# Rescheduling across engines: PE warm-up length, probability transposes placed among the GLA score matmuls, the final square-sum fold moved to GpSimd, and a weight-split reorder on VectorE

A Trainium2 kernel in raw Bass, reviewed for correctness before it was run.

## The reference

~~~python
import jax, jax.numpy as jnp
from jax import lax
import numpy as np
D_MODEL = 1024
BATCH = 1
SEQ = 256
DEPTH = 2
CHUNK = 64
WINDOW = 128
WINDOW_CHUNKS = WINDOW // CHUNK
EPS = 1e-6
NEG_INF = -1e30
N_Q_HEADS = 8
N_KV_HEADS = 2
HEAD_DIM = 64
ATTN_WIDTH = N_Q_HEADS * HEAD_DIM
KV_WIDTH = N_KV_HEADS * HEAD_DIM
GLA_HEADS = 4
GLA_WIDTH = D_MODEL - ATTN_WIDTH
GLA_HEAD_V = GLA_WIDTH // GLA_HEADS
GLA_KEY_WIDTH = GLA_WIDTH // 2
GLA_HEAD_K = GLA_KEY_WIDTH // GLA_HEADS
GATE_RANK = 16
GATE_TAU = 16.0
D_FF = 2816
IN_COLS = ATTN_WIDTH + 2 * KV_WIDTH + 2 * GLA_KEY_WIDTH + GLA_WIDTH + GATE_RANK + GLA_WIDTH
kernel_name = "hymba_swa_sink_gla_macaron"
def rmsnorm(x, g):
    xf = x.astype(jnp.float32)
    y = xf * lax.rsqrt(jnp.mean(xf * xf, axis=-1, keepdims=True) + EPS)
    return (y * g.astype(jnp.float32)).astype(x.dtype)
def swiglu(x, w_gate, w_up, w_down):
    a = jnp.einsum('bsd,df->bsf', x, w_gate)
    u = jnp.einsum('bsd,df->bsf', x, w_up)
    return jnp.einsum('bsf,fd->bsd', jax.nn.silu(a) * u, w_down)
def alibi_slopes(n_heads):
    return jnp.exp2(-8.0 * jnp.arange(1, n_heads + 1, dtype=jnp.float32) / n_heads)
def sliding_window_attention(q, k, v, sinks):
    B, S = q.shape[0], q.shape[1]
    nc = S // CHUNK
    grp = N_Q_HEADS // N_KV_HEADS
    qc = q.reshape(B, nc, CHUNK, N_KV_HEADS, grp, HEAD_DIM)
    kc = k.reshape(B, nc, CHUNK, N_KV_HEADS, HEAD_DIM)
    vc = v.reshape(B, nc, CHUNK, N_KV_HEADS, HEAD_DIM)
    def shift(t, w):
        return jnp.pad(t, ((0, 0), (w, 0), (0, 0), (0, 0), (0, 0)))[:, :nc]
    kw = jnp.concatenate([shift(kc, w) for w in range(WINDOW_CHUNKS - 1, -1, -1)], axis=2)
    vw = jnp.concatenate([shift(vc, w) for w in range(WINDOW_CHUNKS - 1, -1, -1)], axis=2)
    scores = jnp.einsum('bnqhgd,bnkhd->bnhgqk', qc, kw,
                        preferred_element_type=jnp.float32) * (HEAD_DIM ** -0.5)
    qpos = (WINDOW_CHUNKS - 1) * CHUNK + jnp.arange(CHUNK)
    kpos = jnp.arange(WINDOW_CHUNKS * CHUNK)
    dist = jnp.abs(qpos[:, None] - kpos[None, :]).astype(jnp.float32)
    slopes = alibi_slopes(N_Q_HEADS).reshape(N_KV_HEADS, grp)
    bias = -slopes[:, :, None, None] * dist
    src_chunk = jnp.arange(nc)[:, None] - (WINDOW_CHUNKS - 1) + (kpos // CHUNK)[None, :]
    valid = (src_chunk >= 0)[None, :, None, None, None, :]
    scores = jnp.where(valid, scores + bias, NEG_INF)
    sink = jnp.broadcast_to(sinks.astype(jnp.float32).reshape(1, 1, N_KV_HEADS, grp, 1, 1),
                            scores.shape[:-1] + (1,))
    probs = jax.nn.softmax(jnp.concatenate([scores, sink], axis=-1), axis=-1)[..., :-1]
    out = jnp.einsum('bnhgqk,bnkhd->bnqhgd', probs.astype(v.dtype), vw)
    return out.reshape(B, S, N_Q_HEADS * HEAD_DIM)
def gla_chunked(q, k, v, log_a):
    B, S = q.shape[0], q.shape[1]
    nc = S // CHUNK
    f32 = jnp.float32
    q = q.astype(f32).reshape(B, nc, CHUNK, GLA_HEADS, GLA_HEAD_K) * (GLA_HEAD_K ** -0.5)
    k = k.astype(f32).reshape(B, nc, CHUNK, GLA_HEADS, GLA_HEAD_K)
    v = v.astype(f32).reshape(B, nc, CHUNK, GLA_HEADS, GLA_HEAD_V)
    la = log_a.astype(f32).reshape(B, nc, CHUNK, GLA_HEADS, GLA_HEAD_K)
    b = lax.cumsum(la, axis=2)
    b_last = b[:, :, -1]
    q_e = q * jnp.exp(b)
    k_e = k * jnp.exp(-b)
    k_end = k * jnp.exp(b_last[:, :, None] - b)
    causal = jnp.tril(jnp.ones((CHUNK, CHUNK), dtype=bool))
    attn = jnp.where(causal, jnp.einsum('bnihd,bnjhd->bnhij', q_e, k_e), 0.0)
    o_intra = jnp.einsum('bnhij,bnjhv->bnihv', attn, v)
    chunk_upd = jnp.einsum('bnjhd,bnjhv->bnhdv', k_end, v)
    chunk_decay = jnp.exp(b_last)
    def step(state, inp):
        dec, upd = inp
        return dec[..., None] * state + upd, state
    init = jnp.zeros((B, GLA_HEADS, GLA_HEAD_K, GLA_HEAD_V), f32)
    _, s_before = lax.scan(step, init, (jnp.swapaxes(chunk_decay, 0, 1), jnp.swapaxes(chunk_upd, 0, 1)))
    s_before = jnp.swapaxes(s_before, 0, 1)
    o_inter = jnp.einsum('bnihd,bnhdv->bnihv', q_e, s_before)
    return (o_intra + o_inter).reshape(B, S, GLA_HEADS, GLA_HEAD_V)
def hybrid_mixer(h, w_in, attn_sinks, attn_out_norm, gla_gate_up, gla_gate_bias, gla_out_norm, w_out):
    B, S, _ = h.shape
    proj = jnp.einsum('bsd,dc->bsc', h, w_in)
    sizes = [ATTN_WIDTH, KV_WIDTH, KV_WIDTH, GLA_KEY_WIDTH, GLA_KEY_WIDTH, GLA_WIDTH, GATE_RANK, GLA_WIDTH]
    cuts = np.cumsum(sizes)[:-1].tolist()
    q_a, k_a, v_a, q_g, k_g, v_g, gate_lr, r_g = jnp.split(proj, cuts, axis=-1)
    attn = sliding_window_attention(q_a.reshape(B, S, N_Q_HEADS, HEAD_DIM),
                                    k_a.reshape(B, S, N_KV_HEADS, HEAD_DIM),
                                    v_a.reshape(B, S, N_KV_HEADS, HEAD_DIM), attn_sinks)
    attn = rmsnorm(attn, attn_out_norm)
    gate_logit = jnp.einsum('bsr,rk->bsk', gate_lr, gla_gate_up) + gla_gate_bias
    log_a = jax.nn.log_sigmoid(gate_logit.astype(jnp.float32)) / GATE_TAU
    o = gla_chunked(q_g.reshape(B, S, GLA_HEADS, GLA_HEAD_K),
                    k_g.reshape(B, S, GLA_HEADS, GLA_HEAD_K),
                    v_g.reshape(B, S, GLA_HEADS, GLA_HEAD_V),
                    log_a.reshape(B, S, GLA_HEADS, GLA_HEAD_K))
    o = rmsnorm(o, gla_out_norm) * jax.nn.silu(r_g.astype(jnp.float32).reshape(B, S, GLA_HEADS, GLA_HEAD_V))
    gla = o.reshape(B, S, GLA_WIDTH).astype(h.dtype)
    mixed = jnp.concatenate([attn, gla], axis=-1)
    return jnp.einsum('bsc,cd->bsd', mixed, w_out)
def setup_inputs(seed: int = 0) -> dict:
    key = jax.random.key(seed)
    ks = jax.random.split(key, 24)
    nrm = lambda k, shape, scale: jax.random.normal(k, shape, jnp.float32) * scale
    gain = lambda k, shape: 1.0 + 0.02 * jax.random.normal(k, shape, jnp.float32)
    L, D, F = DEPTH, D_MODEL, D_FF
    return {
        "x": jax.random.normal(ks[0], (BATCH, SEQ, D), jnp.float32),
        "ffn1_norm": gain(ks[1], (L, D)),
        "ffn1_w_gate": nrm(ks[2], (L, D, F), D ** -0.5),
        "ffn1_w_up": nrm(ks[3], (L, D, F), D ** -0.5),
        "ffn1_w_down": nrm(ks[4], (L, F, D), F ** -0.5),
        "mix_norm": gain(ks[5], (L, D)),
        "w_in": nrm(ks[6], (L, D, IN_COLS), D ** -0.5),
        "attn_sinks": nrm(ks[7], (L, N_Q_HEADS), 0.5),
        "attn_out_norm": gain(ks[8], (L, ATTN_WIDTH)),
        "gla_gate_up": nrm(ks[9], (L, GATE_RANK, GLA_KEY_WIDTH), GATE_RANK ** -0.5),
        "gla_gate_bias": nrm(ks[10], (L, GLA_KEY_WIDTH), 0.1),
        "gla_out_norm": gain(ks[11], (L, GLA_HEAD_V)),
        "w_out": nrm(ks[12], (L, D, D), D ** -0.5),
        "ffn2_norm": gain(ks[13], (L, D)),
        "ffn2_w_gate": nrm(ks[14], (L, D, F), D ** -0.5),
        "ffn2_w_up": nrm(ks[15], (L, D, F), D ** -0.5),
        "ffn2_w_down": nrm(ks[16], (L, F, D), F ** -0.5),
        "final_norm": gain(ks[17], (D,)),
    }
def reference(x, ffn1_norm, ffn1_w_gate, ffn1_w_up, ffn1_w_down, mix_norm, w_in, attn_sinks,
              attn_out_norm, gla_gate_up, gla_gate_bias, gla_out_norm, w_out, ffn2_norm,
              ffn2_w_gate, ffn2_w_up, ffn2_w_down, final_norm):
    for l in range(DEPTH):
        x = x + 0.5 * swiglu(rmsnorm(x, ffn1_norm[l]), ffn1_w_gate[l], ffn1_w_up[l], ffn1_w_down[l])
        x = x + hybrid_mixer(rmsnorm(x, mix_norm[l]), w_in[l], attn_sinks[l], attn_out_norm[l],
                             gla_gate_up[l], gla_gate_bias[l], gla_out_norm[l], w_out[l])
        x = x + 0.5 * swiglu(rmsnorm(x, ffn2_norm[l]), ffn2_w_gate[l], ffn2_w_up[l], ffn2_w_down[l])
    return rmsnorm(x, final_norm)
_drawn_inputs = setup_inputs
def setup_inputs(seed=0):
    import zlib
    import numpy as np
    out = dict(_drawn_inputs(seed))
    spreads = {}
    factors = {'ffn1_norm': 3.634,
     'attn_out_norm': 13.384,
     'gla_gate_bias': 2.728,
     'gla_out_norm': 20.429,
     'ffn2_norm': 6.114,
     'final_norm': 8.248,
     'attn_sinks': 4.845}
    for name, (base, spread) in spreads.items():
        noise = np.random.default_rng([zlib.crc32(name.encode()), seed]).standard_normal(out[name].shape)
        drawn = base * np.exp(spread * noise) if base else spread * noise
        out[name] = __import__('jax').numpy.asarray(drawn.astype(out[name].dtype))
    for name, factor in factors.items():
        out[name] = (out[name] * factor).astype(out[name].dtype)
    return out
~~~

## The kernel before

This version passed the check below.

Parts that the change does not touch are left out, as marked.

~~~python
from contextlib import ExitStack
import concourse.bass as bass
from concourse import mybir
F32 = mybir.dt.float32
F32R = mybir.dt.float32r
I32 = mybir.dt.int32
ALU = mybir.AluOpType
ACT = mybir.ActivationFunctionType
AX = mybir.AxisListType
P = 128
SEQ = 256
D = 1024
DEPTH = 2
KT = D // P
TT = SEQ // P
FF = 2816
UC = 256
GROUPS = FF // UC
FT = UC // P
CHUNK = 64
NCH = SEQ // CHUNK
HEADS = 8
HD = 64
GH = 4
DK = 64
RANK = 16
TAU = 16.0
EPS = 1e-6
SLOT = KT * UC
WIDE = UC + RANK
C_Q, C_K, C_V = 0, 512, 640
C_QG, C_KG, C_VG, C_LR, C_RG = 768, 1024, 1280, 1792, 1808
IN_COLS = 2320
G_MIX, G_FFN2, G_NEXT = 0, KT, 2 * KT
G_ATT = 3 * KT
G_BIAS = G_ATT + 4
G_GLA = G_BIAS + 2
G_SINK = G_GLA + 1
G_UP = G_SINK + HEADS
NPAR = G_UP + 256
SEEN = 320
K_DIST, K_MASK, K_ID = 0, SEEN, SEEN + P
NCST = K_ID + P
FU = 3 * GROUPS
MU = 15
LU = 2 * FU + MU
FFN_TURN = (0, (FU + MU) // 3)
MIX_TURN = FU // 3
TURNS = LU // 3
PIECES = KT // 2
WO_K = [(0,), (1,), (2, 3), (4,), (5,), (6, 7)]
WIDTH = [SLOT, KT * WIDE] + [SLOT] * 7 + [D * len(ks) for ks in WO_K]
(M_KV, M_V1, M_Q0, M_Q1, M_QG, M_KG, M_V0, M_R0, M_R1, M_WO) = range(10)
PAIRED = [M_Q0, M_Q1, M_WO, M_WO + 1, M_WO + 2]
BLOCKS = ((1, 64, 192), (0, 256, 128))
ST = 1
WARM = 20
SETS = 5
RS = 12
MAGIC = float(0x5F3759DF)
def head(s):
    return s // 2 + 4 * (s % 2)
def trunk(nc, xt, par_d, gain0_d, cst_d, fg, fu, fd, w_in, w_out, out):
    ctx = ExitStack()
    with ctx:
        def sb(name, shape, dt=F32):
            return ctx.enter_context(nc.sbuf_tensor(name, shape, dt))
        def sem(name):
            return ctx.enter_context(nc.semaphore(name))
        raw = sb("raw", [P, 3, KT * WIDE])
        whi = sb("whi", [P, 3, KT * WIDE], F32R)
        wlo = sb("wlo", [P, 3, KT * WIDE], F32R)
        resid = sb("resid", [P, KT, SEQ])
        xhi = sb("xhi", [P, KT, SEQ], F32R)
        xlo = sb("xlo", [P, KT, SEQ], F32R)
        sq = sb("sq", [P, KT, SEQ])
        sqsum = sb("sqsum", [P, SEQ])
        sqsum_a = sb("sqsum_a", [P, SEQ])
# ... lines 79 to 114 left out
        S = sb("S", [P, HEADS, 3 * P])
        PT = sb("PT", [P, HEADS, 3 * P])
# ... lines 117 to 120 left out
        L = sb("L", [P, HEADS, 2])
# ... lines 122 to 124 left out
        AT = sb("AT", [P, 8, P])
# ... lines 126 to 129 left out
        ps = [ctx.enter_context(nc.psum_tensor(f"ps{i}", [P, 512], F32)) for i in range(8)]
# ... lines 131 to 160 left out
        xlo_done = sem("xlo_done")
        sq_done = sem("sq_done")
        pool_step = sem("pool_step")
        sqsum_done = sem("sqsum_done")
        ss_done = sem("ss_done")
        rs_step, part_step = sem("rs_step"), sem("part_step")
# ... lines 167 to 170 left out
            sem(n) for n in ("a_done", "silu_done", "u_done", "h_done", "hhi_done", "hlo_done"))
        kv_ev, lr_tok_ev, lr_ps, lr_ev, q_ev = (sem(n) for n in ("kv_ev", "lr_tok_ev", "lr_ps", "lr_ev", "q_ev"))
        vt_ps, va_ev, logit_ps = sem("vt_ps"), sem("va_ev"), sem("logit_ps")
        z_ev, gate_act, lg_done, la_done, b_done, bd_done = (
            sem(n) for n in ("z_ev", "gate_act", "lg_done", "la_done", "b_done", "bd_done"))
        eb_done, enb_done, eend_done = sem("eb_done"), sem("enb_done"), sem("eend_done")
        qg_ev, qe_done, kg_ev, ke_done, kend_done = (
            sem(n) for n in ("qg_ev", "qe_done", "kg_ev", "ke_done", "kend_done"))
        sc_ps, S_ev, max_done, soft_step, nm_done, ds_done = (
            sem(n) for n in ("sc_ps", "S_ev", "max_done", "soft_step", "nm_done", "ds_done"))
        exp_done, es_done, inv_step, pn_done = (
            sem(n) for n in ("exp_done", "es_done", "inv_step", "pn_done"))
        ket_ps, ket_ev, pt_ps, pt_ev, pv_ps, at_ev = (
            sem(n) for n in ("ket_ps", "ket_ev", "pt_ps", "pt_ev", "pv_ps", "at_ev"))
        v_ev, A_ps, A_ev, upd_ps, st_done = (sem(n) for n in ("v_ev", "A_ps", "A_ev", "upd_ps", "st_done"))
        rg_ev, sg_done, o_ps, o_ev, og_done = (sem(n) for n in ("rg_ev", "sg_done", "o_ps", "o_ev", "og_done"))
        asq_done, asum_done, ass_done, adiag_done, rA_ps = (
            sem(n) for n in ("asq_done", "asum_done", "ass_done", "adiag_done", "rA_ps"))
        osq_done, oss_done, odiag_done, rG_ps = (
            sem(n) for n in ("osq_done", "oss_done", "odiag_done", "rG_ps"))
        am_done, mhi_done, mlo_done = sem("am_done"), sem("mhi_done"), sem("mlo_done")
        fin_sum, scaled_done, final_r = sem("fin_sum"), sem("scaled_done"), sem("final_r")
        s_fin, s_out = sem("fin"), sem("stored")
        block = ctx.enter_context(nc.Block())
        @block.sync
        def _(sp):
            def load(slot, turn, src, width, shape):
                sp.wait_ge(lo_done, 3 * turn + slot - 2)
                sp.sem_inc(waits_met, 1)
                dst = raw[:, slot, 0:width]
                if shape:
                    dst = dst.rearrange(*shape[0], **shape[1])
                sp.dma_start(dst, src).then_inc(loaded[slot], 16)
            by_k = (("p (k c) -> p k c",), dict(k=KT))
            by_f = (("p (k c) -> p k c",), dict(k=FT))
            def up_unit(w, l, g):
                return w[bass.ds(l, 1), :, bass.ds(g * UC, UC)].rearrange("a (k p) c -> p (a k) c", p=P)
            def down_unit(w, l, g):
                return w[bass.ds(l, 1), bass.ds(g * UC, UC), :].rearrange("a (k p) c -> p (a k) c", p=P)
            def group0(f, l, turn):
                load(0, turn, up_unit(fg[f], l, 0), SLOT, by_k)
                load(1, turn, up_unit(fu[f], l, 0), SLOT, by_k)
            def group(f, l, g, turn):
# ... lines 214 to 216 left out
            for u, (w, c) in enumerate(((fg[0], 0), (fu[0], 0), (fg[0], UC))):
                pieces = w[0, :, c:c + UC].rearrange("(k p) c -> p k c", p=P)
                for p in range(PIECES):
                    two = slice(2 * p, 2 * p + 2)
                    if u == 0:
                        sp.dma_start(resid[:, two, :], xt[:, two, :]).then_inc(s_x[p], 16)
                    if u == 0 and p == 0:
                        sp.dma_start(gain0[:, :], gain0_d).then_inc(s_gain0, 16)
                    sp.dma_start(raw[:, u, 0:SLOT].rearrange("p (k c) -> p k c", k=KT)[:, two, :],
                                 pieces[:, two, :]).then_inc(s_piece[u][p], 16)
                if u == 1:
                    sp.dma_start(cst[:, :], cst_d).then_inc(s_cst, 16)
            with sp.Fori(0, DEPTH) as l:
                t0 = l * TURNS
                load(0, t0 + 1, up_unit(fu[0], l, 1), SLOT, by_k)
# ... lines 232 to 242 left out
                for i in range(MU):
                    if i in cols:
                        n = WIDTH[i] // KT
                        src, shape = wi[:, :, cols[i]:cols[i] + n], by_k
                    elif i in PAIRED:
                        if i in (M_Q0, M_Q1):
                            c = C_Q + (i - M_Q0) * P
# ... lines 250 to 277 left out
            for m in range(KT // 2):
                sp.wait_ge(s_fin, m + 1)
                sp.dma_start(out[:, 2 * m:2 * m + 2, :], sq[:, 2 * m:2 * m + 2, :]).then_inc(s_out, 16)
            sp.wait_ge(s_out, 16 * (KT // 2))
        @block.tensor
        def _(pe):
# ... lines 284 to 319 left out
            def square_sums(v):
                pe.wait_ge(sqsum_done, v + 1)
                for t in range(TT):
                    last = pe.matmul(ps[3][:, t:t + 1], sqsum[:, t * P:(t + 1) * P], ones[:, 0:1],
# ... lines 324 to 368 left out
            def ffn(f, l):
# ... lines 370 to 391 left out
                finish(2, t + GROUPS - 1, D, [hhi[1][:, i, :] for i in range(FT)],
                       [hlo[1][:, i, :] for i in range(FT)], True)
            def project(i, t, o, between=None):
                slot, turn = i % 3, t + i // 3
                split_ready(slot, turn)
# ... lines 397 to 411 left out
            def scores(s, l):
                j, b, bank = s // 2, HD * (s % 2), 5 + s % 3
                if s >= 3:
                    pe.wait_ge(S_ev, HEADS * l + s - 2)
                for t, a, n in BLOCKS:
                    last_key = (t + 1) * P
# ... lines 418 to 420 left out
                last.then_inc(sc_ps, 1)
            def turn_probs(s, l):
                bank = 5 + s % 3
                pe.wait_ge(pn_done, HEADS * l + s + 1)
                if s < 3:
                    pe.wait_ge(S_ev, HEADS * (l + 1))
                else:
                    pe.wait_ge(pt_ev, HEADS * l + s - 2)
                for b in range(3):
                    last = pe.transpose(ps[bank][:, b * P:(b + 1) * P], S[:, s, b * P:(b + 1) * P], ident)
                last.then_inc(pt_ps, 1)
            def mix(l):
# ... lines 433 to 466 left out
                project_tokens(M_V0, t, [ps[0][:, 0:UC], ps[0][:, UC:2 * UC]])
                for s in range(6, HEADS):
                    scores(s, l)
                pe.wait_ge(qg_ev, ev)
# ... lines 471 to 474 left out
                    for tt in range(TT):
                        last = pe.transpose(ps[4][:, (2 * j + tt) * P:(2 * j + tt + 1) * P],
                                            kend[:, j, tt * P:(tt + 1) * P], ident)
                last.then_inc(ket_ps, 1)
                for s in range(3):
                    turn_probs(s, l)
                pe.wait_ge(ke_done, ev)
                pe.wait_ge(qe_done, ev)
                for h in range(GH):
                    j, b = h // 2, DK * (h % 2)
                    if h == 0:
                        pe.wait_ge(va_ev, ev)
                    if h == 1:
                        pe.wait_ge(ket_ev, ev)
                    for tt in range(TT):
                        c = (2 * j + tt) * P
                        last = pe.matmul(ps[3 + h % 2][:, c:c + P], ke[b:b + DK, j, tt * P:(tt + 1) * P],
                                         qe[b:b + DK, j, tt * P:(tt + 1) * P],
                                         start=True, stop=True, skip_group_check=True)
                    if h >= 2:
                        last.then_inc(A_ps, 1)
                for s in range(3, HEADS):
                    turn_probs(s, l)
                pe.wait_ge(va_ev, ev)
                for j in range(4):
                    bank = (7, 5)[j // 2]
                    pe.wait_ge(pt_ev, HEADS * l + max(2 * j + 2, (6, 7)[j // 2]))
                    for s in (2 * j, 2 * j + 1):
                        b = HD * (s % 2)
                        o = tiles(bank)[b:b + HD, j % 2, :]
                        pe.matmul(o[:, 0:P], va[:, 0, b:b + HD], PT[:, s, 2 * P:3 * P],
                                  start=True, stop=True, skip_group_check=True)
                        pe.matmul(o[:, P:2 * P], va[:, 0, b:b + HD], PT[:, s, 0:P],
                                  start=True, stop=False, skip_group_check=True)
                        last = pe.matmul(o[:, P:2 * P], va[:, 1, b:b + HD], PT[:, s, P:2 * P],
                                         start=False, stop=True, skip_group_check=True)
                    if j % 2:
                        last.then_inc(pv_ps, 1)
                pe.wait_ge(v_ev, 4 * ev)
                pe.wait_ge(pt_ev, HEADS * ev)
                pe.sem_inc(waits_met, 1)
                for c in range(3):
                    if c == 1:
# ... lines 518 to 536 left out
                for h in range(GH):
                    j, b = h // 2, DK * (h % 2)
                    o = tiles(1 + h % 2)[:, h // 2, :]
                    for tt in range(TT):
                        pe.matmul(o[:, tt * P:(tt + 1) * P], vg[:, tt, h * P:(h + 1) * P], AT[:, 4 * (h % 2) + 2 * j + tt, :],
                                  start=(h < 2 and tt == 0), stop=False, skip_group_check=True)
                        for c in (2 * tt, 2 * tt + 1):
                            if c:
# ... lines 545 to 553 left out
                for i in range(M_WO, MU - 1):
# ... lines 555 to 561 left out
                    for n, k in enumerate(ks):
                        for m in range(KT):
                            w_hi, w_lo = weights(slot, n, D, m * P, P)
                            last = three(acc[m // 2][:, m % 2, :], w_hi, w_lo, xhi[:, k, :], xlo[:, k, :],
                                         k == 0 and m % 2 == 0, False)
                        if k == 2:
                            pe.wait_ge(o_ev, 2 * ev)
# ... lines 569 to 573 left out
                    if i == M_WO:
                        pe.wait_ge(rg_ev, 2 * ev)
                        pe.wait_ge(osq_done, 2 * ev)
                        for h in range(GH):
                            for tt in range(TT):
                                last = pe.matmul(ps[0][:, 2 * h + tt:2 * h + tt + 1],
                                                 sq[:, 4 + h, tt * P:(tt + 1) * P], ones[:, 0:1],
                                                 start=True, stop=True, skip_group_check=True)
                        last.then_inc(oss_done, 1)
                pe.wait_ge(mlo_done, 4 * ev)
                i, ks = MU - 1, WO_K[-1]
                finish(i % 3, t + i // 3, D, [xhi[:, k, :] for k in ks], [xlo[:, k, :] for k in ks], True)
            pe.sem_inc(unit_done, ST)
            pe.wait_ge(s_set, 1)
            for _ in range(WARM):
                pe.matmul(ps[3][:, 0:P], ones[:, :], ones[:, :], start=True, stop=True, skip_group_check=True)
            pe.wait_ge(s_set, SETS)
            first_group()
            pe.wait_ge(s_cst, 16)
            with pe.Fori(0, DEPTH) as l:
                ffn(0, l)
                mix(l)
                begin_ffn(l, 3 * l + 2, l * TURNS + FFN_TURN[1])
                ffn(1, l)
                with pe.If(l < DEPTH - 1):
                    begin_ffn(l, 3 * (l + 1), (l + 1) * TURNS)
            for p in range(1, KT // 2):
                if p == 1:
                    pe.wait_ge(fin_sum, 1)
                else:
                    pe.wait_ge(sq_done, 4 * (3 * DEPTH - 1) + p + 1)
                for t in range(TT):
                    for m in (2 * p, 2 * p + 1):
                        last = pe.matmul(ps[3][:, t:t + 1], sq[:, m, t * P:(t + 1) * P], ones[:, 0:1],
                                         start=m == 2 and t == 0, stop=m == KT - 1, skip_group_check=True)
            last.then_inc(ss_done, 1)
            pe.wait_ge(final_r, 1)
            for t in range(TT):
                last = pe.matmul(ps[3][:, 256 + t * P:256 + (t + 1) * P], rs_y[:, t:t + 1].to_broadcast([P, P]), ident,
                                 start=t == 0, stop=True, skip_group_check=True)
            last.then_inc(rb_ps, 1)
        @block.scalar
        def _(act):
            def split_hi(slot, turn, width=SLOT, halves=False):
                act.wait_ge(loaded[slot], 16 * turn)
                act.wait_ge(unit_done, ST + 3 * turn + slot - 2)
                r, h, _ = split_views(slot, width, halves)
                nc.scalar.activation(h, r, ACT.Copy).then_inc(hi_done, 1)
            def first_hi(u, p):
                act.wait_ge(s_piece[u][p], 16 if u else 32)
                c = slice(2 * p * UC, (2 * p + 2) * UC)
                nc.scalar.activation(whi[:, u, c], raw[:, u, c], ACT.Copy
                                     ).then_inc(hi_piece if p < PIECES - 1 else hi_done, 1)
            def gains(v, gain):
                for p in range(KT // 2):
                    act.wait_ge(resid_up, 4 * v + p + 1)
                    for m in (2 * p, 2 * p + 1):
                        nc.scalar.activation(xhi[:, m, :], resid[:, m, :], ACT.Copy,
                                             scale=gain[:, m:m + 1]).then_inc(xhi_done, 1)
                    nc.scalar.activation(sq[:, 2 * p:2 * p + 2, :], resid[:, 2 * p:2 * p + 2, :],
                                         ACT.Square).then_inc(sq_done, 1)
            def silu(n):
                act.wait_ge(a_done, n + 1)
                nc.scalar.activation(s32[:, :, :], a32[:, :, :], ACT.Silu).then_inc(silu_done, 1)
            def h_hi(hb, n, turn=None):
                act.wait_ge(h_done, n + 1)
                if turn is not None:
                    act.wait_ge(unit_done, ST + 3 * turn + 2)
                nc.scalar.activation(hhi[hb][:, :, :], h32[:, :, :], ACT.Copy).then_inc(hhi_done, 1)
# ... lines 643 to 660 left out
            def mix(l):
                t = l * TURNS + MIX_TURN
                ev = l + 1
                def split_mix(i):
                    if i in PAIRED:
                        in_slot = [u for u in PAIRED if u % 3 == i % 3]
# ... lines 667 to 713 left out
                def probs_out(s):
                    act.wait_ge(pt_ps, HEADS * l + s + 1)
                    nc.scalar.copy(PT[:, s, :], ps[5 + s % 3][:, 0:3 * P]).then_inc(pt_ev, 1)
                exps(0)
# ... lines 718 to 762 left out
            for u in (1, 2):
                for p in range(PIECES):
                    first_hi(u, p)
            with act.Fori(0, DEPTH) as l:
                t0 = l * TURNS
                def to_mixer():
# ... lines 769 to 779 left out
                def to_next():
                    with act.If(l < DEPTH - 1):
                        split_hi(0, t0 + TURNS)
                        split_hi(1, t0 + TURNS)
                        gains(3 * l + 3, par[:, G_NEXT:G_NEXT + KT])
                        split_hi(2, t0 + TURNS)
                ffn(1, l, to_next)
            v = 3 * DEPTH
            for p in range(KT // 2):
                act.wait_ge(resid_up, 4 * v + p + 1)
                nc.scalar.activation(sq[:, 2 * p:2 * p + 2, :], resid[:, 2 * p:2 * p + 2, :],
                                     ACT.Square).then_inc(sq_done, 1)
            for m in range(KT):
                nc.scalar.activation(work[:, m, :], resid[:, m, :], ACT.Copy,
                                     scale=par[:, G_NEXT + m:G_NEXT + m + 1]).then_inc(scaled_done, 1)
        @block.vector
        def _(dve):
            def split_lo(slot, turn, width=SLOT, halves=False):
                dve.wait_ge(hi_done, 3 * turn + slot + 1)
                r, h, lo = split_views(slot, width, halves)
                nc.vector.tensor_tensor(lo, r, h.bitcast(F32), ALU.subtract).then_inc(lo_done, 1)
            def gain_lo(v, m, gain):
                dve.wait_ge(xhi_done, KT * v + m + 1)
                nc.vector.scalar_tensor_tensor(out=xlo[:, m, :], in0=resid[:, m, :], scalar=gain[:, m:m + 1],
                                               in1=xhi[:, m, :].bitcast(F32), op0=ALU.mult, op1=ALU.subtract
                                               ).then_inc(xlo_done, 1)
            def first_lo(u, p):
                if p < PIECES - 1:
                    dve.wait_ge(hi_piece, (PIECES - 1) * u + p + 1)
                else:
                    dve.wait_ge(hi_done, u + 1)
                c = slice(2 * p * UC, (2 * p + 2) * UC)
                nc.vector.tensor_tensor(wlo[:, u, c], raw[:, u, c], whi[:, u, c].bitcast(F32), ALU.subtract
                                        ).then_inc(lo_piece if p < PIECES - 1 else lo_done, 1)
            def residual(v, last_unit, scale, gain):
                for p in range(KT // 2):
                    if p < 3:
                        dve.wait_ge(acc_pair, 3 * (v - 1) + p + 1)
                    else:
                        dve.wait_ge(unit_done, ST + last_unit + 1)
                    x = resid[:, 2 * p:2 * p + 2, :]
                    nc.vector.scalar_tensor_tensor(out=x, in0=acc[p], scalar=scale, in1=x,
                                                   op0=ALU.mult, op1=ALU.add).then_inc(resid_up, 1)
                    if gain is None:
                        if p == 2:
                            dve.wait_ge(sq_done, 4 * (v - 1) + 2)
                            nc.vector.tensor_tensor(sq[:, 2:4, :], sq[:, 0:2, :], sq[:, 2:4, :], ALU.add
                                                    ).then_inc(fin_sum, 1)
                    elif p:
                        gain_lo(v, 2 * p - 2, gain)
                        gain_lo(v, 2 * p - 1, gain)
                if gain is not None:
                    gain_lo(v, KT - 2, gain)
                    gain_lo(v, KT - 1, gain)
            def rsqrt(call, sums, n, count):
                base = RS * call
                v, t, a, y = rs_v[:, 0:n], rs_t[:, 0:n], rs_a[:, 0:n], rs_y[:, 0:n]
                def then(k, ins):
                    ins.then_inc(rs_step, 1)
                    dve.wait_ge(rs_step, base + k)
                then(1, nc.vector.tensor_scalar(v, sums, 1.0 / count, EPS, ALU.mult, ALU.add))
                then(2, nc.vector.tensor_scalar(t, v.bitcast(I32), 1, None, ALU.logical_shift_right))
                then(3, nc.vector.tensor_scalar(y.bitcast(I32), t, -1.0, MAGIC, ALU.mult, ALU.add))
                for k in (4, 7, 10):
                    then(k, nc.vector.tensor_tensor(a, y, y, ALU.mult))
                    then(k + 1, nc.vector.scalar_tensor_tensor(out=a, in0=a, scalar=-0.5, in1=v,
                                                               op0=ALU.mult, op1=ALU.mult))
                    then(k + 2, nc.vector.scalar_tensor_tensor(out=y, in0=a, scalar=1.5, in1=y,
                                                               op0=ALU.add, op1=ALU.mult))
            def diagonals(call, n):
                nc.vector.tensor_copy(rs_parts[:, 0:n], rs_y[:, 0:n]).then_inc(part_step, 1)
# ... lines 851 to 903 left out
            def mix(l):
                t = l * TURNS + MIX_TURN
                v = 3 * l + 1
                ev = l + 1
                def split_mix(i):
                    split_lo(i % 3, t + i // 3, WIDTH[i], halves=i in (M_Q0, M_Q1))
                def done(i):
# ... lines 911 to 932 left out
                def biased(s):
                    dve.wait_ge(sc_ps, HEADS * l + s + 1)
                    nc.vector.scalar_tensor_tensor(out=S[:, s, 64:384], in0=dist, scalar=2.0 ** -(head(s) + 1),
                                                   in1=ps[5 + s % 3][:, 64:384], op0=ALU.mult, op1=ALU.add
# ... lines 937 to 943 left out
                for j in range(2):
                    nc.vector.tensor_tensor_scan(bb[:, j, :], keep[:, :], la[:, j, :], 0.0,
                                                 ALU.mult, ALU.add).then_inc(b_done, 1)
                dve.wait_ge(b_done, 2 * ev)
                for j in range(2):
# ... lines 949 to 955 left out
                def maxima(half):
                    h = slice(4 * half, 4 * half + 4)
                    n = 2 * l + half
                    dve.wait_ge(S_ev, HEADS * l + 4 * half + 4)
                    for tt, a, w in BLOCKS:
                        nc.vector.tensor_reduce(mx[:, h, tt:tt + 1], S[:, h, a:a + w], AX.X, ALU.max
# ... lines 962 to 964 left out
                    dve.wait_ge(soft_step, n + 1)
                    nc.vector.tensor_scalar(nm[:, h, :], mx[:, h, :], -1.0, None, ALU.mult).then_inc(nm_done, 1)
                    nc.vector.tensor_tensor(ds[:, h, :], sink[:, h, :], mx[:, h, :], ALU.subtract
                                            ).then_inc(ds_done, 1)
                def normalised(half):
                    h = slice(4 * half, 4 * half + 4)
                    n = 2 * l + half
                    dve.wait_ge(es_done, n + 1)
                    nc.vector.tensor_tensor(Lt[:, h, :], L[:, h, :], es[:, h, :], ALU.add).then_inc(inv_step, 1)
                    dve.wait_ge(inv_step, 2 * n + 1)
                    nc.vector.reciprocal(Li[:, h, :], Lt[:, h, :]).then_inc(inv_step, 1)
# ... lines 976 to 997 left out
                split_mix(8)
                for s in range(6, HEADS):
                    biased(s)
                maxima(1)
                normalised(0)
                split_mix(9)
                normalised(1)
                for b in range(2):
# ... lines 1006 to 1015 left out
                for c in (1, 2):
                    dve.wait_ge(st_done, 5 * l + 2 * c - 1)
                    for j in range(2):
                        new = upd[c][:, j, :]
                        last_token = (c + 1) * CHUNK - 1
                        nc.vector.scalar_tensor_tensor(out=Sta[:, c, j, :], in0=Sta[:, c - 1, j, :],
                                                       scalar=eb[:, j, last_token:last_token + 1], in1=new,
                                                       op0=ALU.mult, op1=ALU.add).then_inc(st_done, 1)
                split_mix(10)
                dve.wait_ge(ass_done, ev)
                rsqrt(5 * l + 2, ps[3][:, 0:TT], TT, 512)
# ... lines 1027 to 1034 left out
                                                           in1=ps[3][:, 256:512], op0=ALU.mult, op1=ALU.mult)
                    e.then_inc(am_done, 1)
                def mixed_lo(b, src):
                    dve.wait_ge(mhi_done, 4 * l + b + 1)
                    nc.vector.tensor_tensor(xlo[:, 2 * b:2 * b + 2, :], src,
                                            xhi[:, 2 * b:2 * b + 2, :].bitcast(F32), ALU.subtract
                                            ).then_inc(mlo_done, 1)
                for b in range(2):
                    mixed_lo(b, at32[:, 2 * b:2 * b + 2, :])
                split_mix(11)
                dve.wait_ge(osq_done, 2 * ev)
                dve.wait_ge(sg_done, 2 * ev)
                nc.vector.scalar_tensor_tensor(out=o32[:, :, :].rearrange("p a b -> p (a b)"),
                                               in0=o32[:, :, :].rearrange("p a b -> p (a b)"),
                                               scalar=par[:, G_GLA:G_GLA + 1],
                                               in1=sg[:, :, :].rearrange("p a b -> p (a b)"),
                                               op0=ALU.mult, op1=ALU.mult).then_inc(og_done, 1)
                dve.wait_ge(oss_done, ev)
                rsqrt(5 * l + 3, ps[0][:, 0:8], 8, P)
                diagonals(5 * l + 3, 8).then_inc(odiag_done, 1)
                split_mix(12)
                split_mix(13)
                dve.wait_ge(og_done, ev)
                dve.wait_ge(rG_ps, ev)
                for b in range(2):
                    o = o32[:, 2 * b:2 * b + 2, :]
                    nc.vector.tensor_tensor(o, o, tiles(1 + b), ALU.mult).then_inc(am_done, 1)
                for b in range(2):
                    mixed_lo(2 + b, o32[:, 2 * b:2 * b + 2, :])
                split_mix(14)
            nc.vector.memset(ones[:, :], 1.0).then_inc(s_set, 1)
            nc.vector.memset(AT[:, :, :], 0.0).then_inc(s_set, 1)
            nc.vector.memset(keep[:, :], 1.0).then_inc(s_keep, 1)
            dve.wait_ge(s_keep, 1)
            nc.vector.memset(keep[:, :].rearrange("p (c t) -> p c t", c=NCH)[:, :, 0:1], 0.0).then_inc(s_set, 1)
            nc.vector.memset(S[:, :, 0:64], 0.0).then_inc(s_set, 1)
            dve.wait_ge(s_set, 1)
            nc.vector.tensor_copy(ones_r[:, :], ones[:, :]).then_inc(s_set, 1)
            dve.wait_ge(s_set, SETS)
            dve.wait_ge(s_gain0, 16)
            for p in range(PIECES):
                dve.wait_ge(s_x[p], 32)
                for m in (2 * p, 2 * p + 1):
                    gain_lo(0, m, gain0)
                first_lo(0, p)
            dve.sem_inc(resid_up, KT // 2)
            for u in (1, 2):
                for p in range(PIECES):
                    first_lo(u, p)
            dve.wait_ge(s_cst, 16)
            with dve.Fori(0, DEPTH) as l:
                t0 = l * TURNS
                t1 = t0 + FFN_TURN[1]
# ... lines 1088 to 1092 left out
                def to_next():
                    with dve.If(l < DEPTH - 1):
                        split_lo(0, t0 + TURNS)
                        residual(3 * l + 3, 3 * (t0 + TURNS) - 1, 0.5, par[:, G_NEXT:G_NEXT + KT])
# ... lines 1097 to 1104 left out
                ffn(1, l, 3 * l + 2, to_next)
            v = 3 * DEPTH
            residual(v, 3 * DEPTH * TURNS - 1, 0.5, None)
            dve.wait_ge(ss_done, v + 1)
            rsqrt(5 * DEPTH, ps[3][:, 0:TT], TT, D)
            dve.sem_inc(final_r, 1)
            dve.wait_ge(rb_ps, v + 1)
            dve.wait_ge(scaled_done, KT)
            for p in range(KT // 2):
                nc.vector.tensor_tensor(sq[:, 2 * p:2 * p + 2, :], work[:, 2 * p:2 * p + 2, :],
                                        ps[3][:, 256:512].unsqueeze(1).to_broadcast([P, 2, SEQ]),
                                        ALU.mult).then_inc(s_fin, 1)
        @block.gpsimd
        def _(pool):
            def add(o, a, b):
                return nc.gpsimd.tensor_tensor(o, a, b, ALU.add)
            def flat(a, b):
                return sq[:, a:b, :].rearrange("p m t -> p (m t)")
            def sum_squares(v, steps):
                pool.wait_ge(sq_done, 4 * v - 3)
                for p in (1, 2, 3):
                    pool.wait_ge(sq_done, 4 * v - 3 + p)
                    add(flat(0, 2), flat(0, 2), flat(2 * p, 2 * p + 2)).then_inc(pool_step, 1)
                    pool.wait_ge(pool_step, steps + p)
                add(sqsum[:, :], sq[:, 0, :], sq[:, 1, :]).then_inc(sqsum_done, 1)
            for p in range(KT // 2):
                pool.wait_ge(s_x[p], 32)
                x = resid[:, 2 * p:2 * p + 2, :]
                nc.gpsimd.tensor_tensor(sq[:, 2 * p:2 * p + 2, :], x, x, ALU.mult).then_inc(pool_step, 1)
            for p in (1, 2, 3):
                pool.wait_ge(pool_step, 3 + p)
                add(flat(0, 2), flat(0, 2), flat(2 * p, 2 * p + 2)).then_inc(pool_step, 1)
            pool.wait_ge(pool_step, 7)
            add(sqsum[:, :], sq[:, 0, :], sq[:, 1, :]).then_inc(sqsum_done, 1)
            with pool.Fori(0, DEPTH) as l:
                s = 10 * l + 7
                sum_squares(3 * l + 1, s)
                pool.wait_ge(asq_done, 2 * l + 2)
                add(flat(0, 2), flat(0, 2), flat(2, 4)).then_inc(pool_step, 1)
                pool.wait_ge(pool_step, s + 4)
                add(sqsum_a[:, :], sq[:, 0, :], sq[:, 1, :]).then_inc(asum_done, 1)
                sum_squares(3 * l + 2, s + 4)
                with pool.If(l < DEPTH - 1):
                    sum_squares(3 * l + 3, s + 7)
def _layouts(a):
    import numpy as np
    def tiles(g):
        return np.ascontiguousarray(g.reshape(-1, P).T)
    x = np.ascontiguousarray(a["x"][0].T.reshape(KT, P, SEQ).transpose(1, 0, 2))
    par = np.zeros((DEPTH, P, NPAR), np.float32)
    for l in range(DEPTH):
        par[l, :, G_MIX:G_MIX + KT] = tiles(a["mix_norm"][l])
        par[l, :, G_FFN2:G_FFN2 + KT] = tiles(a["ffn2_norm"][l])
        par[l, :, G_NEXT:G_NEXT + KT] = tiles(a["ffn1_norm"][l + 1] if l + 1 < DEPTH else a["final_norm"])
        att = a["attn_out_norm"][l].reshape(2, 4, HD)
        par[l, :, G_ATT:G_ATT + 4] = att.transpose(0, 2, 1).reshape(P, 4)
        par[l, :, G_BIAS:G_BIAS + 2] = tiles(a["gla_gate_bias"][l])
        par[l, :, G_GLA] = a["gla_out_norm"][l]
        par[l, :, G_SINK:G_SINK + HEADS] = a["attn_sinks"][l][[head(s) for s in range(HEADS)]][None, :]
        par[l, 0:RANK, G_UP:G_UP + 256] = a["gla_gate_up"][l]
    return x, par, tiles(a["ffn1_norm"][0])
def _constants():
    import numpy as np
    c = np.zeros((P, NCST), np.float32)
    for tt, a, n in BLOCKS:
        q = tt * P + np.arange(P)[:, None]
        k = (tt + 1) * P - n + np.arange(n)[None, :]
        back = q // CHUNK - k // CHUNK
        a += K_DIST - BLOCKS[0][1]
        c[:, a:a + n] = np.where((back == 0) | (back == 1), -np.abs(q - k), -3e38)
    i = np.arange(P)
    c[:, K_MASK:K_MASK + P] = (i[:, None] // CHUNK == i[None, :] // CHUNK) & (i[:, None] <= i[None, :])
    c[:, K_ID:K_ID + P] = i[:, None] == i[None, :]
    return c
def kernel(**inputs):
# ... lines 1180 to 1189 left out
    ap = {n: nc.dram_tensor(f"in_{n}", v.shape, F32, kind="ExternalInput").ap() for n, v in arrays.items()}
    out = nc.dram_tensor("out_x", (P, KT, SEQ), F32, kind="ExternalOutput").ap()
# ... lines 1192 to 1194 left out
    y = np.asarray(r.results[0]["out_x"])
    return np.ascontiguousarray(y.transpose(1, 0, 2).reshape(D, SEQ).T)[None]
~~~

## The change

The change shortens waits without altering the arithmetic. PE runs fewer warm-up matmuls, and three probability transposes are placed between the GLA intra-chunk score matmuls so that PE has work while ScalarE evicts earlier transposes. The first fold of the final RMSNorm's squares moves from VectorE to GpSimd, which leaves VectorE free for the last residual adds. In the mixer, VectorE finishes the normalised GLA output and its low parts before it splits weight unit 13, because PE needs unit 12's operands first.

~~~diff
--- before.py
+++ after.py
@@ -53,9 +53,9 @@
 (M_KV, M_V1, M_Q0, M_Q1, M_QG, M_KG, M_V0, M_R0, M_R1, M_WO) = range(10)
 PAIRED = [M_Q0, M_Q1, M_WO, M_WO + 1, M_WO + 2]
 BLOCKS = ((1, 64, 192), (0, 256, 128))
 ST = 1
-WARM = 20
+WARM = 12
 SETS = 5
 RS = 12
 MAGIC = float(0x5F3759DF)
 def head(s):
@@ -188,9 +188,9 @@
             sem(n) for n in ("asq_done", "asum_done", "ass_done", "adiag_done", "rA_ps"))
         osq_done, oss_done, odiag_done, rG_ps = (
             sem(n) for n in ("osq_done", "oss_done", "odiag_done", "rG_ps"))
         am_done, mhi_done, mlo_done = sem("am_done"), sem("mhi_done"), sem("mlo_done")
-        fin_sum, scaled_done, final_r = sem("fin_sum"), sem("scaled_done"), sem("final_r")
+        scaled_done, final_r = sem("scaled_done"), sem("final_r")
         s_fin, s_out = sem("fin"), sem("stored")
         block = ctx.enter_context(nc.Block())
         @block.sync
         def _(sp):
@@ -492,9 +492,11 @@
                                          qe[b:b + DK, j, tt * P:(tt + 1) * P],
                                          start=True, stop=True, skip_group_check=True)
                     if h >= 2:
                         last.then_inc(A_ps, 1)
-                for s in range(3, HEADS):
+                    if h:
+                        turn_probs(2 + h, l)
+                for s in range(6, HEADS):
                     turn_probs(s, l)
                 pe.wait_ge(va_ev, ev)
                 for j in range(4):
                     bank = (7, 5)[j // 2]
@@ -598,9 +600,9 @@
                 with pe.If(l < DEPTH - 1):
                     begin_ffn(l, 3 * (l + 1), (l + 1) * TURNS)
             for p in range(1, KT // 2):
                 if p == 1:
-                    pe.wait_ge(fin_sum, 1)
+                    pe.wait_ge(sqsum_done, 3 * DEPTH + 1)
                 else:
                     pe.wait_ge(sq_done, 4 * (3 * DEPTH - 1) + p + 1)
                 for t in range(TT):
                     for m in (2 * p, 2 * p + 1):
@@ -819,14 +821,9 @@
                         dve.wait_ge(unit_done, ST + last_unit + 1)
                     x = resid[:, 2 * p:2 * p + 2, :]
                     nc.vector.scalar_tensor_tensor(out=x, in0=acc[p], scalar=scale, in1=x,
                                                    op0=ALU.mult, op1=ALU.add).then_inc(resid_up, 1)
-                    if gain is None:
-                        if p == 2:
-                            dve.wait_ge(sq_done, 4 * (v - 1) + 2)
-                            nc.vector.tensor_tensor(sq[:, 2:4, :], sq[:, 0:2, :], sq[:, 2:4, :], ALU.add
-                                                    ).then_inc(fin_sum, 1)
-                    elif p:
+                    if p and gain is not None:
                         gain_lo(v, 2 * p - 2, gain)
                         gain_lo(v, 2 * p - 1, gain)
                 if gain is not None:
                     gain_lo(v, KT - 2, gain)
@@ -1052,16 +1049,16 @@
                 dve.wait_ge(oss_done, ev)
                 rsqrt(5 * l + 3, ps[0][:, 0:8], 8, P)
                 diagonals(5 * l + 3, 8).then_inc(odiag_done, 1)
                 split_mix(12)
-                split_mix(13)
                 dve.wait_ge(og_done, ev)
                 dve.wait_ge(rG_ps, ev)
                 for b in range(2):
                     o = o32[:, 2 * b:2 * b + 2, :]
                     nc.vector.tensor_tensor(o, o, tiles(1 + b), ALU.mult).then_inc(am_done, 1)
                 for b in range(2):
                     mixed_lo(2 + b, o32[:, 2 * b:2 * b + 2, :])
+                split_mix(13)
                 split_mix(14)
             nc.vector.memset(ones[:, :], 1.0).then_inc(s_set, 1)
             nc.vector.memset(AT[:, :, :], 0.0).then_inc(s_set, 1)
             nc.vector.memset(keep[:, :], 1.0).then_inc(s_keep, 1)
@@ -1145,8 +1142,10 @@
                 add(sqsum_a[:, :], sq[:, 0, :], sq[:, 1, :]).then_inc(asum_done, 1)
                 sum_squares(3 * l + 2, s + 4)
                 with pool.If(l < DEPTH - 1):
                     sum_squares(3 * l + 3, s + 7)
+            pool.wait_ge(sq_done, 4 * (3 * DEPTH - 1) + 2)
+            add(flat(2, 4), flat(0, 2), flat(2, 4)).then_inc(sqsum_done, 1)
 def _layouts(a):
     import numpy as np
     def tiles(g):
         return np.ascontiguousarray(g.reshape(-1, P).T)
~~~

## The check

The check is the build for the chip, then a run in the instruction-level simulator with its race detector on. The run must end, and the outputs must be finite and agree with the reference within bounds. The ways it can end:

A. it passes
B. a data race: two accesses to the same memory (SBUF, PSUM or DRAM) that nothing orders, a PSUM bank conflict among them
C. a semaphore race: a wait that different increments can meet, or an increment or clear that is not ordered with a wait and can change what the wait sees
D. deadlock or hang: instructions wait on each other for ever, whether the build finds the cycle, the simulator stops, or the run times out
E. NaN or inf turns up in an output or on the way
F. wrong values: finite, but they differ from the reference by more than the check allows
G. a read of memory that was never written or still holds another tile's data, or an access out of bounds
H. the build refuses the kernel: no space, an operand or instruction that the hardware rules do not allow, or a check of the builder such as low-precision accumulation
I. the chip stops the program with an error

## The review, before the run

**1. Transposes among the A matmuls (deadlock, PSUM).** `turn_probs(2 + h, l)` for h = 1, 2, 3 gives s = 3, 4, 5, and the later loop gives 6 and 7. Each head is turned once and in order, so the `pt_ps` counts hold.

The transposes write banks 5, 6 and 7 (`5 + s % 3`). The A matmuls write banks 3 and 4 (`3 + h % 2`), so they share no bank. Reuse of banks 5 to 7 is still guarded by `pe.wait_ge(pt_ev, HEADS * l + s - 2)`. `last` inside `turn_probs` is local, and `A_ps` is attached to the A matmul before the call.

The new hazard is a cycle:
- A for h=2 now follows the waits of s=3 (`pn_done` 8l+4, `pt_ev` 8l+1).
- A for h=3 also follows those of s=4 (`pn_done` 8l+5, `pt_ev` 8l+2).

On VectorE, `normalised(0)`, `split_mix(9)` and `normalised(1)` run in that order. The `for b in range(2)` block, where the A eviction should sit, comes after them. So `pn_done` does not need A.

`split_mix(9)` needs ScalarE's split of unit 9, which waits for units up to 6. PE has finished `M_V0`, unit 6, before this point.

The remaining risk is ScalarE waiting on A before `probs_out(0)` or `probs_out(1)`. Those lines are not shown. Masking A needs a tensor operand, which points to VectorE, and nothing visible makes ScalarE a consumer of A.

**2. Final fold on GpSimd.** `sqsum_done` receives 1 before the loop, 3 in trip 0 and 2 in trip 1, which makes 6. The new add makes 7. PE waits for `3 * DEPTH + 1` = 7, and the earlier `square_sums(v)` waits reach at most 6.

`sq_done` receives four per `gains` call for v = 1 to 5, so 20. The pool waits for 4·5+2 = 22, which means final pieces 0 and 1 have been squared. Only ScalarE increments `sq_done`, and only GpSimd increments `sqsum_done`.

The add reads `flat(0, 2)` and `flat(2, 4)` and writes exactly over its second input. PE then sums m = 2 and 3 after this add, and m = 4 to 7 after `sq_done` 23 and 24. Every square is counted once.

VectorE's final writes into `sq` are ordered behind the pool's reads: pool → `sqsum_done` → PE → `ss_done` → VectorE. ScalarE writes `sq[:, 4:8]` while the pool uses `sq[:, 0:4]`, so these do not overlap. The dropped `sq_done` wait on VectorE guarded only the fold it used to perform. All operands are fp32 in SBUF, which GpSimd may access.

**3. `split_mix(13)` after the GLA low parts.** Units 12, 13 and 14 still increment `lo_done` in order. The new order would hang only if `rG_ps` or the high parts of `mixed_lo(2 + b)` needed unit 13's low part.

Unit 12 holds k=4, whose operand is itself a product of rG. PE therefore has to issue rG before unit 12's matmuls, and so before it waits for unit 13.

ScalarE's split of unit 14 needs units up to 11 consumed, and its load needs low parts only up to unit 11. Unit 16's load into slot 1 waits for unit 13's low part, so it moves later but stays safe. Nothing needed for `mhi_done` depends on unit 16.

`og_done` still orders the in-place `o32` multiply, and `mhi_done` still orders the low parts.

**4. Warm-up.** Twelve matmuls write the same `ps[3][:, 0:P]` columns as twenty did. `ones` is ready by `s_set` 1, and no result is read.

**5. Build and numerics.** Every shown use of `fin_sum` is gone. `if p and gain is not None` keeps the old behaviour for calls with gains. The sums keep the same terms. No new buffer is allocated and no uninitialised read appears.

The place that deserves the least trust is the interleaved transposes, because ScalarE's eviction order is partly hidden.

Chances: A 90%, B 3%, C 1%, D 4%, E 0.3%, F 0.8%, G 0.3%, H 0.5%, I 0.1%.

Forecast: A.

## The result

The version passed the check.

## Which parts matter

Each of these was run through the same check:

- the change without its part at lines 192 to 192 (from `fin_sum, scaled_done, final_r = sem("fin_sum"), sem("scaled_done"), se`) of the kernel before: passed the check

## Why

The change reorders work and moves one fold to another engine. It holds because, in the printed code, each consumer that the change touches still waits on a count that is not reached before its own producer has run.

**Interleaved transposes, PSUM side.** `turn_probs(2 + h, l)` for h = 1, 2, 3 turns heads 3, 4 and 5, and `for s in range(6, HEADS)` turns 6 and 7. Heads 0 to 2 are turned earlier, so the order is still 0 to 7. That order matters because `pt_ps` carries only a count: `probs_out(s)` waits for `HEADS * l + s + 1` and then reads bank `5 + s % 3`. With `3 + h`, the fourth increment would belong to head 4 in bank 6, while ScalarE would read bank 5 for head 3 (not run). The score matmuls write banks 3 and 4, so a `start=True` there does not touch the transposes' banks.

**Interleaved transposes, deadlock side.** In PE order, the matmul for h = 2 follows `turn_probs(3, l)`, which waits for `pn_done` 8l+4 and `pt_ev` 8l+1. The matmul for h = 3 also follows `turn_probs(4, l)`, which waits for 8l+5 and 8l+2. In VectorE order, `normalised(0)`, `split_mix(9)` and `normalised(1)` stand before the following `for b in range(2)` block. PE waits for the normalised probabilities, and a VectorE wait for `A_ps` in that block would come later, so no cycle forms through such a wait; ScalarE's order is partly hidden, and there the pass is the evidence. A VectorE wait for the h = 3 matmul's `A_ps` increment ahead of `normalised(1)` would have closed one (not run): VectorE would wait for that matmul, and PE would hold it behind head 4's probabilities.

**Final fold.** `sqsum_done` gets 1 before the loop, 3 in the first trip and 2 in the last, which makes 6. The new add makes 7, and PE waits for `3 * DEPTH + 1` = 7. A wait for 6 would already be met by the last in-loop sum, leaving PE's read of `sq[:, 2:4]` unordered with the fold (not run).

The pool waits for `4 * (3 * DEPTH - 1) + 2` = 22 on `sq_done`. Five `gains` calls give 20, and final pieces 0 and 1 give 21 and 22. With 21, the add could read piece 1 before ScalarE writes it (not run). PE reads pieces 2 and 3 only after 23 and 24. VectorE's final writes into `sq` come after `ss_done`, which PE signals after its `sqsum_done` wait, so the pool's reads are ordered before them.

**Moved weight split.** Units 12, 13 and 14 still raise `lo_done` in that order. `WO_K` gives k = 4 to unit 12, and that operand is a product of the broadcast behind `rG_ps`. PE must therefore issue that broadcast before unit 12's matmuls, and so before it needs unit 13. The next load into slot 1, three units after 13, needs unit 13's low part, but nothing on the path to `mhi_done` needs that load. Putting 14 ahead of 13 would have let one unit's increment stand for the other's (not run).

**Warm-up.** The twelve matmuls write the same columns of `ps[3]`, and no result of theirs is read.

**What the evidence settles.** The full version passed. The run without the part at line 192 keeps an unused `fin_sum` semaphore and also passed, so that declaration is inert. No run separates the other parts; their explanation rests on the counts above.

## On a chip

The pass shows nothing of speed: the TensorE page of the Trainium skill says the array's clock is released after about 3.4 µs of sustained activity in a free-running window, so whether twelve warm-up matmuls suffice needs a chip run. Whether the interleaving and the GpSimd fold save time is likewise open; nothing shown measures it.

## The review in hindsight

The forecast was right. The deciding step was to list the new waits ahead of the h = 2 and h = 3 score matmuls with numbers and place them against VectorE's order: "So `pn_done` does not need A." The second was counting `sqsum_done` to 7 and checking that earlier waits "reach at most 6", which rules out a PE read of `sq[:, 2:4]` before the fold and an earlier wait that needs the new increment.

The review stated its open point, ScalarE's partly hidden order, as a risk and kept a small chance on deadlock. The passing run closes that point. No real flaw shows in its counts or in its use of unit 12's operand to clear the moved split.

## What to carry to other kernels

When work is interleaved on one in-order engine, write down each wait that now precedes an existing producer, and check that no consumer of that producer must run first to satisfy it. When a fold moves to another engine and reuses a running semaphore, total its increments over every trip and conditional, and confirm that the new wait exceeds every value reached before the fold. Where a semaphore carries only a count, check that the items still complete in the order its consumers assume.
